# A change to a kernel

A Trainium2 kernel in raw Bass. Each change is traced through the code before it is run; then its result is given, and at the end why.

## The inputs

From the reference program:

~~~python
D_MODEL = 1024
BATCH = 1
SEQ = 1024
DEPTH = 1
HEAD_DIM = 64
D_MIX = D_MODEL
D_ATTN = D_MIX // 2
D_SGU = D_MIX - D_ATTN
N_ATTN_HEADS = D_ATTN // HEAD_DIM
N_SGU_GROUPS = D_SGU // HEAD_DIM
SGU_GROUP_DIM = D_SGU // N_SGU_GROUPS
D_IN_PROJ = 3 * D_ATTN + 2 * D_SGU
DILATED_BRANCHES = ((128, 1), (512, 4), (2048, 16))
SGU_CHUNK = 128
D_FF = 4 * D_MODEL
N_REL_BUCKETS = 32
REL_MAX_DISTANCE = 1024
RMS_EPS = 1e-6
LN_EPS = 1e-5
NEG_INF = -1e30
N_HEADS = 8
N_KV_HEADS = 2
ATTN_WIDTH = N_HEADS * HEAD_DIM
CONV_CH = D_MODEL - ATTN_WIDTH
N_IDX_HEADS = 8
IDX_DIM = 64
TOPK_MAX = 256
CONV_K = 31
D_FF_2 = 4 * D_MODEL
ROPE_THETA = 500000.0
Q_BLOCK = 128
EPS = 1e-6
SPLITS = (ATTN_WIDTH, N_KV_HEADS * HEAD_DIM, N_KV_HEADS * HEAD_DIM,
          N_IDX_HEADS * IDX_DIM, IDX_DIM, N_IDX_HEADS, 2 * CONV_CH)
D_IN = ATTN_WIDTH + 4 * N_KV_HEADS * HEAD_DIM // 2 + N_IDX_HEADS * IDX_DIM + IDX_DIM + N_IDX_HEADS + 2 * CONV_CH
_drawn_inputs = setup_inputs
def setup_inputs(seed=0):
    out = dict(first_inputs(seed))
    for name, value in second_inputs(seed + 1).items():
        if name != "x":
            out[name + "_2"] = value
    return out
def setup_inputs(seed=0):
    import zlib
    import numpy as np
    out = dict(_drawn_inputs(seed))
    spreads = {}
    factors = {'sgu_ln_b': 5.699,
     'b_ada_2': 6.038,
     'g_mix_2': 8.0,
     'conv_b_2': 56.694,
     'conv_norm_g_2': 44.689,
     'conv_norm_b_2': 64.0,
     'g_mlp_2': 8.0,
     'g_final_2': 8.408}
    for name, (base, spread) in spreads.items():
        noise = np.random.default_rng([zlib.crc32(name.encode()), seed]).standard_normal(out[name].shape)
        drawn = base * np.exp(spread * noise) if base else spread * noise
        out[name] = __import__('jax').numpy.asarray(drawn.astype(out[name].dtype))
    for name, factor in factors.items():
        out[name] = (out[name] * factor).astype(out[name].dtype)
    return out
~~~

## The kernel

This version passes the check below. Parts that the changes do not touch are left out, as marked.

~~~python
from contextlib import ExitStack
import numpy as np
import concourse.bass as bass
from concourse import mybir
F32 = mybir.dt.float32
F32R = mybir.dt.float32r
U32 = mybir.dt.uint32
U8 = mybir.dt.uint8
I32 = mybir.dt.int32
ACT = mybir.ActivationFunctionType
ALU = mybir.AluOpType
AX = mybir.AxisListType
P = 128
S = 1024
D = 1024
KT_N = D // P
HALF = 512
NT = S // P
DH = 64
HEADS = 8
ATT = HEADS * DH
D_FF = 4 * D
GROUPS = D_FF // D
TOPK = 256
TOPK_TILE = TOPK // P
CONV_K = 31
# ... lines 27 to 31 left out
RMS_EPS = 1e-6
SGU_EPS = 1e-5
BITS = 31
IN1, N_IN1 = 0, 20
OUT1 = IN1 + N_IN1
FFN1 = OUT1 + 8
IN2, N_IN2 = FFN1 + 16 * GROUPS, 19
OUT2 = IN2 + N_IN2
FFN2 = OUT2 + 8
# ... lines 41 to 57 left out
A_WHI = A_RAW + 8192
A_WLO = A_WHI + 8192
A_XT = A_WLO + 8192
A_XH = A_XT + 32768
A_XL = A_XH + 32768
A_R = A_XL + 32768
N_STRIP = 512
N_TABLE = 2 * S + 2 * N_STRIP
# ... lines 66 to 89 left out
class Tally:
    def __init__(self, sem, n=0):
        self.sem, self.n = sem, n
    def inc(self, ins):
        self.n += 1
        ins.then_inc(self.sem, 1)
    def wait(self, eng, by=0):
        self.n += by
        if self.n > 0:
            eng.wait_ge(self.sem, self.n)
def build(nc, slabs, ada, xT, vecs, lnrow, sgu_wT, rel_bias, positions, consts, hot, outT, dbg=None):
    ctx = ExitStack()
    def at(name, shape, off, dt=F32):
        return nc.alloc_sbuf_tensor_at(name, shape, dt, offset=off)
    def sem(name):
        return ctx.enter_context(nc.semaphore(name))
# ... lines 106 to 108 left out
    freq = cst[:, 4 * P:4 * P + 1]
# ... lines 110 to 116 left out
    whi = [at(f"whi{b}", [P, KT_N, P], A_WHI + 4096 * b, F32R) for b in range(2)]
    wlo = [at(f"wlo{b}", [P, KT_N, P], A_WLO + 4096 * b, F32R) for b in range(2)]
    XT = at("XT", [P, KT_N, S], A_XT)
    XH = at("XH", [P, KT_N, S], A_XH, F32R)
    XL = at("XL", [P, KT_N, S], A_XL, F32R)
    NORM0 = A_R + 32768
    SQ = [at(f"SQ{b}", [P, S], NORM0 + 4096 * b) for b in range(2)]
    SSQ = at("SSQ", [P, S], NORM0 + 8192)
    DG = at("DG", [P, NT, P], NORM0 + 12288)
    HF = [at(f"HF{b}", [P, S], NORM0 + 16384 + 4096 * b) for b in range(2)]
    XRE = at("XRE", [P, 4, S], NORM0 + 24576)
    SQF = [at(f"SQF{b}", [P, S], A_XL + 4096 * b) for b in range(2)]
    SSQF = at("SSQF", [P, S], A_XL + 8192)
    DGF = at("DGF", [P, NT, P], A_XL + 12288)
    ACC = at("ACC", [P, KT_N, S], A_R)
# ... lines 132 to 134 left out
    TT = [at(f"TT{b}", [P, S], A_XT + 4096 * b) for b in range(2)]
# ... lines 136 to 156 left out
    RELU = at("RELU", [P, S], A_R + 65536)
    USQ = at("USQ", [P, S], A_R + 65536 + 4096)
    RBS = at("RBS", [P, S], A_R + 65536 + 4096)
    ADA = [at(f"ADA{b}", [P, KT_N, P], A_R + 65536 + 8192 + 4096 * b) for b in range(2)]
# ... lines 161 to 167 left out
    SC = at("SC", [P, N_SCORE], o); o += 4 * N_SCORE
    MASK01 = at("MASK01", [P, 3 * P], o); o += 4 * 3 * P
    A_COS = o
    COS = at("COS", [P, S], o); o += 4096
    SIN = at("SIN", [P, S], o); o += 4096
# ... lines 173 to 178 stand in the diff
    CUH = at("CUH", [P, S + PAD], A_COS + 12288, F32R)
    CUL = at("CUL", [P, S + PAD], A_COS + 12288 + 4224, F32R)
# ... lines 181 to 194 left out
    o = A_XT
    CU = at("CU", [P, 4, S + PAD], o); o += 16 * (S + PAD)
# ... lines 197 to 203 stand in the diff
    assert o <= A_XH
    MASKR = at("MASKR", [P, 3 * P], A_SIG, F32R)
    MK = [at(f"MK{b}", [P, S], at_b, F32R) for b, at_b in enumerate((A_R + 16384, A_SIG))]
    G = [nc.alloc_psum_tensor(f"G{b}", [P, 2, HALF], F32) for b in range(2)]
    TP = [nc.alloc_psum_tensor(f"TP{b}", [P, 2, HALF], F32) for b in range(2)]
    x_spill = nc.dram_tensor("x_spill", [D, S], F32, kind="Internal").ap()
    tab_spill = nc.dram_tensor("tab_spill", [HEADS * N_TABLE], F32, kind="Internal").ap()
# ... lines 211 to 224 left out
    silc = small("silc", 8)
# ... lines 226 to 239 left out
    hi_ready, lo_ready = sem("hi_ready"), sem("lo_ready")
    slab_done = sem("slab_done")
    psum_free = [sem(f"psum_free{b}") for b in range(2)]
# ... lines 243 to 246 left out
    x_hi, x_split = sem("x_hi"), sem("x_split")
    turned_in, turned, turn_out = sem("turned_in"), sem("turned"), sem("turn_out")
    sq_ready, sq_used = sem("sq_ready"), sem("sq_used")
# ... lines 250 to 263 left out
    sums2_out, inverse2_ready, att2_scaled = sem("sums2_out"), sem("inverse2_ready"), sem("att2_scaled")
    consts_ready, ones2_set = sem("consts_ready"), sem("ones2_set")
# ... lines 266 to 271 stand in the diff
    xre_loaded = [sem(f"xre_loaded{b}") for b in range(4)]
    xt_ready = sem("xt_ready")
    spilled, x_back = sem("spilled"), sem("x_back")
    usq_ready, u_hi, u_split = sem("usq_ready"), sem("u_hi"), sem("u_split")
    ada_loaded = [sem(f"ada_loaded{b}") for b in range(2)]
    ada_prod, ada_red, mod_col, mod_ready = sem("ada_prod"), sem("ada_red"), sem("mod_col"), sem("mod_ready")
    silc_ready = sem("silc_ready")
    pos_loaded, angle_ready, rope_ready = sem("pos_loaded"), sem("angle_ready"), sem("rope_ready")
# ... lines 280 to 292 left out
    Gf, TPf = [flat(t) for t in G], [flat(t) for t in TP]
    UNITS2 = [(i, r) for i in range(NT) for r in ((0, 1) if i < NT - 1 else (1, 0))]
    STEPS = [(u, c) for u, (i, r) in enumerate(UNITS2) for c in range(i + 1)]
    last_step = [max(n for n, (v, _) in enumerate(STEPS) if v == u) for u in range(len(UNITS2))]
# ... lines 297 to 329 left out
    def far_keys(back, tile):
        c, a = divmod(tile, 2)
        first = S - 1 - c - 4 * (P * a + P - 1)
# ... lines 333 to 350 left out
    def slabs_of(eng, g0, first, last, body):
        pairs = (last - first) // 2
        if pairs >= 2:
            with eng.Fori(0, pairs) as t:
                for j in range(2):
                    g = g0 + first + j
                    body(t * 2 + (first + j), t * 2 + g, g % 2, t + g // 2)
            first += 2 * pairs
        for m in range(first, last):
            g = g0 + m
            body(m, g, g % 2, g // 2)
# ... lines 362 to 380 left out
    def _(pool):
# ... lines 382 to 389 left out
        def load_bias(h):
            src = bass.AP(tensor=tab_spill.tensor, offset=h * N_TABLE + S - 896 - (P - 1),
                          ap=[[1, P], [1, 1920]])
            pool.dma_start(BIAS[h % 2][:, :], src).then_inc(bias_loaded[h % 2], 16)
        def load_strips(h):
            src = bass.AP(tensor=tab_spill.tensor, offset=h * N_TABLE + 2 * S, ap=[[1, P], [N_STRIP, 2], [1, 384]])
# ... lines 396 to 458 left out
        pool.wait_ge(xt_ready, KT_N)
        pool.dma_start(spill_v, XT[:, :, :]).then_inc(spilled, 16)
        def ada_load(a, b):
            pool.dma_start(ADA[b][:, :, :].rearrange("p k n -> p (k n)"),
                           ada[bass.ds(a, 1), :, :].rearrange("a p n -> p (a n)")
                           if not isinstance(a, int) else ada[a, :, :]).then_inc(ada_loaded[b], 16)
        pool.wait_ge(x_split, 24)
# ... lines 466 to 478 stand in the diff
                               silc[:, :].unsqueeze(2).broadcast_to([P, KT_N, P]), ALU.mult).then_inc(ada_prod, 1)
        pool.wait_ge(spilled, 16)
        pool.wait_ge(slab_done, 1 + IN2)
        residual_tiles(spill_v)
        pool.wait_ge(xt_ready, 2 * KT_N)
# ... lines 484 to 490 stand in the diff
        for c in (0, 2):
            pool.affine_select(out=MASK01[:, c * P:(c + 1) * P], in_=MASK01[:, c * P:(c + 1) * P], compare_op=ALU.is_ge,
                               fill=-FAR, base=0, pattern=[[-1, P]], channel_multiplier=1).then_inc(mask01, 1)
        pool.wait_ge(roped, 1)
        pool.dma_start(KI[DH:P, :], KI[0:DH, :]).then_inc(ki_doubled, 16)
        for n, i in enumerate(range(TOPK_TILE, NT)):
            pool.wait_ge(idx_added, HEADS * (n + 1))
# ... lines 498 to 504 left out
        for c in range(8):
            first, n = 4 * c, min(4, CONV_K - 4 * c)
# ... lines 507 to 539 left out
    def _(act):
        aseq = Tally(act_seq)
        t_sqi, t_squ = Tally(sq_ready), Tally(sq_used)
        t_var, t_root = Tally(var_ready), Tally(root_ready)
        t_hf = Tally(hf_ready)
        def hi(g, b, h):
            act.wait_ge(raw_loaded[b], h * 16 + 16)
            if not (isinstance(g, int) and g < 2):
                act.wait_ge(slab_done, g)
            act.activation(whi[b][:, :, :].rearrange("p k n -> p (k n)"), raw[b][:, :], ACT.Copy).then_inc(hi_ready, 1)
        def hi_next(g, b, h):
            hi(g + 1, 1 - b, h + (1 if b else 0))
        def square(k, src, wait, sq=SQ):
# ... lines 553 to 556 left out
        def squares(src, wait):
            for k in range(KT_N):
                square(k, src, wait(k))
        def norm_root():
            t_var.wait(act, 1)
            t_root.inc(act.activation(root[:, :], var[:, :], ACT.Sqrt))
        def splits(n, dst, bias=None, func=ACT.Identity, scale=None):
            for k in range(n):
                t_hf.wait(act, 1)
                act.activation(XH[:, dst + k, :], HF[k % 2][:, :], ACT.Identity,
# ... lines 567 to 572 stand in the diff
        act.activation(cwh[:, :], vec[:, VCOL["conv_w"]:VCOL["conv_w"] + 2 * CONV_K], ACT.Copy).then_inc(cw_hi, 1)
        act.activation(silc[:, :], vec[:, VCOL["c"]:VCOL["c"] + 8], ACT.Silu).then_inc(silc_ready, 1)
        splits(KT_N, 0)
        def to_qk(dst, scale, off):
            def body(m, g, b, h):
                hi_next(g, b, h)
                act.wait_ge(slab_done, g + 2)
                act.activation(dst[:, bass.ds(m + (-off), 1), :].rearrange("p a t -> p (a t)")
                               if not isinstance(m, int) else dst[:, m - off, :],
                               Gf[b], ACT.Copy, scale=scale).then_inc(psum_free[b], 1)
# ... lines 583 to 589 stand in the diff
                act.activation(TT[b][:, :], Gf[b], func).then_inc(psum_free[b], 1)
            return body
        slabs_of(act, IN1, 0, 2, to_tt(ACT.Gelu_apprx_tanh, 0))
        slabs_of(act, IN1, 2, 8, to_tt(ACT.Gelu_apprx_tanh, 0))
        for m in range(4):
            g = IN1 + S_Q1 + m
            hi_next(g, g % 2, g // 2)
            act.wait_ge(slab_done, g + 2)
# ... lines 598 to 644 left out
        def dilated_attention():
# ... lines 646 to 650 left out
            for n in range(NT * HEADS):
                h, d = divmod(n, NT)
                if d == 4 and h + 1 < HEADS:
                    guard_row(h + 1)
                act.wait_ge(st_taken, n + 1)
# ... lines 656 to 661 stand in the diff
                    sums_copy(h - 1)
                if d == 3 and h:
# ... lines 664 to 672 left out
        def turned_hi(k0, n, base):
            for k in range(n):
                act.wait_ge(turned, base + k + 1)
                act.activation(XH[:, k0 + k, :], TPf[(base + k) % 2], ACT.Copy).then_inc(x_hi, 1)
        act.wait_ge(slab_done, 1 + OUT1)
# ... lines 678 to 680 left out
        for k in range(2, 4):
            act.wait_ge(st_ready, NT * HEADS)
            attended(k)
# ... lines 684 to 712 stand in the diff
                            act.wait_ge(usq_ready, u + 1)
                            act.activation(RELU[:, :], Gf[b], ACT.Relu).then_inc(psum_free[b], 1)
                        act.wait_ge(usq_ready, u + 2)
# ... lines 716 to 738 stand in the diff
                hi_next(g, g % 2, g // 2)
            act.wait_ge(slab_done, g + 2)
            for s, v in waits:
                act.wait_ge(s, v)
            act.activation(dst, Gf[g % 2], func, scale=scale).then_inc(psum_free[g % 2], 1)
# ... lines 744 to 838 left out
        for n in range(len(STEPS)):
# ... lines 840 to 842 left out
            act.activation(PT2[n % 4][:, :], G[0][:, n % 2, :], ACT.Exp, scale=-1.0).then_inc(p2_ready, 1)
# ... lines 844 to 847 left out
            if c == 0 and 2 <= u + 1 < len(UNITS2):
                shift(u + 1)
# ... lines 850 to 855 stand in the diff
            if last_step[u] + PV_BEHIND >= len(STEPS):
                sums_inverse(u)
        act.wait_ge(att2_scaled, 2 * len(UNITS2))
        for k in range(4):
            act.activation(XH[:, k, :], QT2[:, k, :], ACT.Copy).then_inc(x_hi, 1)
        norm_root()
        for j in range(4):
            t_hf.wait(act, 1)
            if j >= 2:
                act.wait_ge(x_split, 36 + j - 1)
            act.activation(HC[j % 2][:, :], YC[:, j, :], ACT.Silu, scale=V("conv_g", j),
                           bias=V("conv_nb", j)).then_inc(act_seq, 1)
            aseq.n += 1
# ... lines 869 to 874 stand in the diff
        norm_root()
    @block.tensor
    def _(pe):
        t_sq, t_stat = Tally(sq_used), Tally(stat_ready)
        t_diag, t_spread = Tally(diag_ready), Tally(spread_ready)
        def product(g, b, h, xh, xl, fresh=None, base=0, before_last=None, order=range(KT_N)):
            pe.wait_ge(lo_ready, g + 1)
            pe.wait_ge(psum_free[b], h + 1)
            for at_k, k in enumerate(order):
                if fresh is not None:
                    pe.wait_ge(fresh, base + at_k + 1)
                if before_last and at_k == KT_N - 1:
                    before_last()
                for n, (w, x) in enumerate(((whi, xh), (whi, xl), (wlo, xh))):
                    for half in range(2):
# ... lines 890 to 895 stand in the diff
        def norm_stat(tiles, ssq, out=TP[1]):
            t_sq.wait(pe, tiles)
            for t in range(NT):
                last = pe.matmul(out[:, 0, t:t + 1], ssq[:, t * P:(t + 1) * P], ones[:, 0:1], start=True, stop=True)
            t_stat.inc(last)
        def norm_spread(dg):
            t_diag.wait(pe, 1)
# ... lines 903 to 906 left out
        def norm(tiles=KT_N, ssq=SSQ, dg=DG):
            norm_stat(tiles, ssq)
            norm_spread(dg)
        pe.wait_ge(params_loaded, 32)
        pe.wait_ge(hot_loaded, 32)
        for c in range(N_TABLE // HALF):
            last = pe.matmul((G[0], G[1], TP[0])[c // 2][0:HEADS, c % 2, :], RB[0:33, :], HOT[0:33, c * HALF:(c + 1) * HALF],
                             start=True, stop=True)
        last.then_inc(tab_made, 1)
# ... lines 916 to 922 stand in the diff
                pe.wait_ge(turn_out, n + (-1))
            for t in range(NT):
                last = pe.transpose(TP[par][:, t // 4, (t % 4) * P:(t % 4 + 1) * P], TT[b][:, t * P:(t + 1) * P], ident)
            last.then_inc(turned, 1)
        def with_turn(n0):
            def body(m, g, b, h):
# ... lines 929 to 935 stand in the diff
            product(IN1 + m, m % 2, m // 2, XH, XL)
# ... lines 937 to 947 left out
        def turn_values(j):
            g = IN1 + S_V1 + j
            pe.wait_ge(psum_free[g % 2], g // 2 + 2)
            for which, keys in ((1, near_keys), (0, far_keys)):
                par = 1 - which
                pe.wait_ge(turn_out, 8 + 2 * j + par - 1)
                for t in range(NT):
                    src = keys(TT[g % 2], t)
# ... lines 956 to 962 left out
        def turn_mixed(src, n, base, xbase, between=None):
# ... lines 964 to 1035 left out
        def dilated_attention():
# ... lines 1037 to 1051 left out
            for n in range(NT * HEADS + PV_BEHIND):
# ... lines 1053 to 1055 left out
                if p % NT == 0 and p <= NT * HEADS:
                    guard_row(p // NT - 1)
                if n >= PV_BEHIND:
                    weighted_values(n - PV_BEHIND)
# ... lines 1060 to 1067 stand in the diff
                pe.wait_ge(ada_red, grp * 12 + (a + 1))
                col = grp * 12 + a
                pe.matmul(TP[1][:, 1, col:col + 1] if isinstance(col, int) else TP[1][:, 1, bass.ds(col, 1)], RED[a % 2][:, :], ones[:, 0:1],
                          start=True, stop=True).then_inc(mod_col, 1)
            def group(grp, m0=0):
                for m in range(m0, 16):
                    g, b = g0 + m, (g0 + m) % 2
                    up = m < 8
                    product(grp * 16 + g, b, grp * 8 + g // 2, XH if up else UH, XL if up else UL,
# ... lines 1077 to 1091 stand in the diff
        norm(KT_N, SSQF, DGF)
        norm()
        def swap_pairs(m):
            g = IN2 + m
            pe.wait_ge(psum_free[g % 2], g // 2 + 2)
            if m:
                pe.wait_ge(roped, m)
            for half in range(2):
                last = pe.matmul(TP[0][:, half, :], swap, T2[m % 2][:, half * HALF:(half + 1) * HALF],
                                 start=True, stop=True)
# ... lines 1102 to 1108 stand in the diff
                for t in range(NT):
                    last = pe.transpose(TP[1][:, 0, t * 8:t * 8 + 8], T2[0][DH:DH + 8, t * P:(t + 1) * P],
# ... lines 1111 to 1209 left out
        def sparse_attention():
# ... lines 1211 to 1217 left out
            for n in range(len(STEPS) + PV_BEHIND):
# ... lines 1219 to 1228 left out
                if n == last_step[len(UNITS2) - 2] + PV_BEHIND:
                    conv_means()
                if n == len(STEPS) + PV_BEHIND - 1:
# ... lines 1232 to 1239 stand in the diff
    @block.vector
    def _(dve):
        d = Tally(dve_seq)
        t_sq, t_squ = Tally(sq_ready), Tally(sq_used)
# ... lines 1244 to 1246 left out
        def seq(ins):
            d.inc(ins)
            d.wait(dve)
# ... lines 1250 to 1252 left out
        def lo(g, b):
            dve.wait_ge(hi_ready, g + 1)
            dve.tensor_tensor(wlo[b][:, :, :].rearrange("p k n -> p (k n)"), raw[b][:, :],
                              whi[b][:, :, :].bitcast(F32).rearrange("p k n -> p (k n)"), ALU.subtract).then_inc(lo_ready, 1)
        def add_square(k, sq=SQ, ssq=SSQ):
# ... lines 1258 to 1260 left out
            else:
                t_squ.wait(dve)
                t_squ.inc(dve.tensor_tensor(ssq[:, :], ssq[:, :], sq[k % 2][:, :], ALU.add))
        def reciprocal_root():
            t_root.wait(dve, 1)
            seq(dve.reciprocal(y0[:, :], root[:, :]))
            seq(dve.tensor_tensor(aa[:, :], y0[:, :], y0[:, :], ALU.mult))
# ... lines 1268 to 1276 stand in the diff
            reciprocal_root()
            t_diag.inc(dve.tensor_tensor(dg[:, :, :], ident.unsqueeze(1).broadcast_to([P, NT, P]),
                                         rstd[:, :].unsqueeze(2).broadcast_to([P, NT, P]), ALU.mult))
            t_spread.wait(dve, 1)
        def split_norm(scale, bias, base):
            def low(k):
                dve.wait_ge(x_hi, base + k + 1)
# ... lines 1284 to 1298 left out
        def residual(src, gain, n0, behind=None):
            for k in range(KT_N):
                seq(dve.scalar_tensor_tensor(out=src[:, k, :], in0=src[:, k, :], scalar=gain(k), in1=TPf[0],
                                             op0=ALU.mult, op1=ALU.mult))
                dve.wait_ge(xre_loaded[k % 4], 16 * (n0 + k // 4 + 1))
# ... lines 1304 to 1308 left out
        dve.wait_ge(tab_made, 1)
        for b, made in enumerate((Gf[0], Gf[1], TPf[0])):
# ... lines 1311 to 1316 stand in the diff
        def only_lo(m, g, b, h):
            lo(g + 1, 1 - b)
# ... lines 1319 to 1336 left out
        def sgu_affine(r, op):
            last = dve.tensor_tensor(NAT[:, 1, :, :], NAT[:, 1, :, :],
# ... lines 1339 to 1343 left out
        def gate(g):
            dve.wait_ge(mixed_mm, g + 1)
            z = NAT[:, 0, :, g * DH:(g + 1) * DH]
            dve.scalar_tensor_tensor(out=z, in0=TP[g % 2][:, 0, :].rearrange("p (n c) -> p n c", n=NT),
                                     scalar=V("sgu_b", g), in1=z, op0=ALU.add, op1=ALU.mult).then_inc(gated, 1)
        def turned_values(j):
            for which in (1, 0):
# ... lines 1351 to 1357 stand in the diff
                sgu_norm()
                dve.wait_ge(sgu_loaded, 48)
# ... lines 1360 to 1374 left out
        def turned_lo(k0, n, base, xbase, between=None):
# ... lines 1376 to 1394 left out
        def biased(n):
# ... lines 1396 to 1403 left out
            dve.tensor_tensor(split(PT[n % 4][:, :]), split(G[n % 4 // 2][:, n % 2, :]), strip(h, d), ALU.subtract).then_inc(st_taken, 1)
        def dilated_attention():
# ... lines 1406 to 1409 left out
                guard(p)
            for n in range(NT * HEADS):
# ... lines 1412 to 1417 stand in the diff
            dve.wait_ge(x_hi, 12 + k + 1)
            if k == 2:
                dve.wait_ge(att_scaled, HEADS)
# ... lines 1421 to 1445 stand in the diff
                        dve.wait_ge(ada_prod, grp * 12 + (a + 1))
                        dve.wait_ge(mod_col, grp * 12 + (a + 1))
                        dve.tensor_reduce(RED[a % 2][:, :], ADA[a % 2][:, :, :].rearrange("p k n -> p n k"), AX.X,
# ... lines 1449 to 1455 stand in the diff
                                dve.wait_ge(u_split, u)
                            dve.scalar_tensor_tensor(out=RELU[:, :], in0=Gf[b], scalar=0.0, in1=RBS[:, :], op0=ALU.max,
                                                     op1=ALU.mult).then_inc(psum_free[b], 1)
                        else:
                            dve.wait_ge(psum_free[b], grp * 8 + (g // 2 + 2))
                            if m:
                                dve.wait_ge(u_split, u)
                            dve.tensor_tensor(USQ[:, :], RELU[:, :], RELU[:, :], ALU.mult).then_inc(usq_ready, 1)
                        dve.wait_ge(usq_ready, u + 2)
                        dve.wait_ge(u_hi, u + 1)
                        dve.tensor_tensor(UL[:, m, :], (USQ if which else RELU)[:, :], UH[:, m, :].bitcast(F32),
                                          ALU.subtract).then_inc(u_split, 1)
                    else:
                        dve.wait_ge(slab_done, grp * 16 + (g + 2))
                        if first:
                            if m == 8:
                                dve.wait_ge(spilled, 16)
                            ins = dve.tensor_copy(XT[:, m - 8, :], Gf[b])
                        else:
                            ins = dve.scalar_tensor_tensor(out=XT[:, m - 8, :], in0=Gf[b], scalar=scale(m - 8),
                                                           in1=XT[:, m - 8, :], op0=ALU.mult, op1=ALU.add)
# ... lines 1477 to 1485 stand in the diff
        dve.wait_ge(mod_col, 50)
        seq(dve.tensor_tensor(mod[:, :], TP[1][:, 1, 0:48], vec[:, VCOL["b_ada"]:VCOL["b_ada"] + 48], ALU.add))
        for r, name in enumerate(("g_mix", "g_mlp")):
# ... lines 1489 to 1516 stand in the diff
            dve.wait_ge(swapped, m + 1)
            dve.tensor_tensor(T1[:, :], T2[m % 2][:, :], COS[:, :], ALU.mult)
            seq(dve.tensor_tensor(dst, TPf[0], SIN[:, :], ALU.mult))
            dve.tensor_tensor(dst, dst, T1[:, :], ALU.add).then_inc(roped, 1)
# ... lines 1521 to 1540 left out
        tiles = [(n, i, SC[:, score_at(i):score_at(i + 1)]) for n, i in enumerate(range(TOPK_TILE, NT))]
# ... lines 1542 to 1658 left out
        def conv_taps(first, end):
            for k in range(first, end):
                j, tap = dve_taps[k]
                w = V("conv_w", j * CONV_K + tap)
                src = CU[:, j, tap:tap + S]
# ... lines 1664 to 1666 left out
                else:
                    dve.wait_ge(dve_seq, tap_done[j])
                    ins = dve.scalar_tensor_tensor(out=YC[:, j, :], in0=src, scalar=w, in1=YC[:, j, :], op0=ALU.mult,
# ... lines 1670 to 1675 left out
        for u in range(-MIN_AHEAD, len(UNITS2)):
# ... lines 1677 to 1683 left out
                    conv_taps(done + taps * j // 4, done + taps * (j + 1) // 4)
            else:
# ... lines 1686 to 1691 stand in the diff
                                     op1=ALU.add).then_inc(conv_centred, 1)
        for j in range(4):
# ... lines 1694 to 1696 left out
        for k in range(4):
            dve.wait_ge(x_hi, 32 + k + 1)
            dve.tensor_tensor(XL[:, k, :], QT2[:, k, :], XH[:, k, :].bitcast(F32), ALU.subtract).then_inc(x_split, 1)
        norm(ATT, RMS_EPS, 4, SQ2, SSQ2, DG2, first=4, stat=G[1])
        for j in range(4):
            t_hf.inc(dve.tensor_tensor(YC[:, j, :], YC[:, j, :], TPf[0], ALU.mult))
        for j in range(4):
            dve.wait_ge(x_hi, 36 + j + 1)
            dve.tensor_tensor(XL[:, 4 + j, :], HC[j % 2][:, :], XH[:, 4 + j, :].bitcast(F32), ALU.subtract).then_inc(x_split, 1)
# ... lines 1706 to 1718 stand in the diff
        for k in range(KT_N):
            t_hf.inc(dve.scalar_tensor_tensor(out=XT[:, k, :], in0=XT[:, k, :], scalar=V("g_final", k), in1=TPf[0],
# ... lines 1721 to 1729 left out
def kernel(**inputs):
# ... lines 1731 to 1734 left out
    one, pair = P, DH
# ... lines 1736 to 1758 left out
    for base in range(0, P, DH):
# ... lines 1760 to 1783 left out
~~~

## The check

Each version is built for the chip and then run in the instruction-level simulator with its race detector on. The run must end, and the outputs must be finite and agree with the reference within bounds. A version can fail by a data race, a semaphore race, a deadlock, NaN or inf, wrong values, a read of memory that it has not written, or a refusal by the build. The simulator fills memory that was never written with NaN and refuses most reads of bytes that still belong to an earlier tile.

## Change 1, to the kernel above

~~~diff
--- before.py
+++ after.py
@@ -173,6 +173,9 @@
     T2 = [at(f"T2_{b}", [P, S], o + 4096 * b) for b in range(2)]; o += 8192
     T1 = at("T1", [P, S], o); o += 4096
     assert o <= nc.sbuf_usable_end
+    ANG = [at(f"ANG{b}", [P, S], A_XH + 4096 * b) for b in range(2)]
+    TURN, ROUND = at("TURN", [P, S], A_XH + 8192), at("ROUND", [P, S], A_XH + 12288)
+    POSI = at("POSI", [P, S], A_XH + 16384, I32)
     M2 = [at(f"M2_{r}", [P, 4, S], A_XH + 16384 * r, F32R) for r in range(2)]
     KS2 = [at(f"KS2_{r}", [P, S], A_COS + 4096 * r, F32R) for r in range(2)]
     KL2 = [at(f"KL2_{r}", [P, S], at_r, F32R) for r, at_r in enumerate((A_COS + 8192, A_XL + 24576))]
@@ -197,7 +200,7 @@
     SIG = at("SIG", [P, S], o); A_SIG = o; o += 4096
     JUNK = at("JUNK", [P, 2, S], o, U8); JUNK2 = at("JUNK2", [P, S], o, mybir.dt.bfloat16); o += 2 * S
     DGM_LAST = [at(f"DGM_LAST{b}", [P, 4, P], o + 4096 * b, F32R) for b in range(2)]
-    TK1 = at("TK1", [P, S], o); POSI = at("POSI", [P, S], o, I32); o += 4096
+    TK1 = at("TK1", [P, S], o); o += 4096
     TK2 = at("TK2", [P, S], o); o += 4096
     UNIT = at("UNIT", [P, P], o, F32R); o += 512
     MINUS = at("MINUS", [P, P], o, F32R); o += 512
@@ -266,6 +269,7 @@
     cw_hi, cw_lo, cu_hi, cu_lo = sem("cw_hi"), sem("cw_lo"), sem("cu_hi"), sem("cu_lo")
     diag0_ready, diag1_ready, conv_used, conv_out = sem("diag0_ready"), sem("diag1_ready"), sem("conv_used"), sem("conv_out")
     masks_made = sem("masks_made")
+    first_scaled = sem("first_scaled")
     stack_hi, stack_lo = sem("stack_hi"), sem("stack_lo")
     mixed_ready, mixed_mm, gated = sem("mixed_ready"), sem("mixed_mm"), sem("gated")
     dve_seq, act_seq, pool_seq = sem("dve_seq"), sem("act_seq"), sem("pool_seq")
@@ -466,13 +470,21 @@
         pool.wait_ge(silc_ready, 1)
         ada_load(0, 0)
         ada_load(1, 1)
-        with pool.Fori(0, 23) as t:
+        with pool.Fori(0, 22) as t:
             for b in range(2):
                 pool.wait_ge(ada_loaded[b], t * 16 + 16)
                 pool.tensor_tensor(ADA[b][:, :, :], ADA[b][:, :, :],
                                    silc[:, :].unsqueeze(2).broadcast_to([P, KT_N, P]), ALU.mult).then_inc(ada_prod, 1)
                 pool.wait_ge(ada_red, t * 2 + (1 + b))
                 ada_load(t * 2 + (2 + b), b)
+        pool.wait_ge(slab_done, 1 + IN2 - 8)
+        pool.dma_start(POSI[:, :], positions.broadcast_to([P, S])).then_inc(pos_loaded, 16)
+        for b in range(2):
+            pool.wait_ge(ada_loaded[b], 16 * 23)
+            pool.tensor_tensor(ADA[b][:, :, :], ADA[b][:, :, :],
+                               silc[:, :].unsqueeze(2).broadcast_to([P, KT_N, P]), ALU.mult).then_inc(ada_prod, 1)
+            pool.wait_ge(ada_red, 45 + b)
+            ada_load(46 + b, b)
         for b in range(2):
             pool.wait_ge(ada_loaded[b], 16 * 24)
             pool.tensor_tensor(ADA[b][:, :, :], ADA[b][:, :, :],
@@ -484,7 +496,6 @@
         pool.dma_start(spill_v, XT[:, :, :]).then_inc(spilled, 16)
         pool.wait_ge(x_split, 32)
         pool.wait_ge(spilled, 32)
-        pool.dma_start(POSI[:, :], positions.broadcast_to([P, S])).then_inc(pos_loaded, 16)
         pool.memset(CU[:, :, 0:PAD], 0.0).then_inc(pool_seq, 1); pseq.n += 1
         pool.memset(MASK01[:, :], 0.0).then_inc(pool_seq, 1); pseq.n += 1
         pseq.wait(pool)
@@ -567,6 +578,7 @@
                                bias=bias(k) if bias else 0.0).then_inc(x_hi, 1)
         act.wait_ge(params_loaded, 32)
         hi(0, 0, 0)
+        hi(1, 1, 0)
         squares(XT, lambda k: (x_loaded, 16 * KT_N))
         norm_root()
         act.wait_ge(params_loaded, 32)
@@ -583,7 +595,8 @@
             return body
         def to_tt(func, n0):
             def body(m, g, b, h):
-                hi_next(g, b, h)
+                if not (isinstance(m, int) and m == n0):
+                    hi_next(g, b, h)
                 act.wait_ge(slab_done, g + 2)
                 if not (isinstance(m, int) and m - n0 < 2):
                     act.wait_ge(turned, m + (-n0 - 1))
@@ -656,6 +669,8 @@
                 act.activation(PT[n % 4][:, :], PT[n % 4][:, :], ACT.Exp).then_inc(pt_ready, 1)
                 if n in (10, 26):
                     round_pair(n // 16 + 2)
+                if n == 40:
+                    hi_next(OUT1, OUT1 % 2, OUT1 // 2)
                 if d == 1 and 1 <= h < HEADS - 1:
                     operands(h + 1)
                 if d == 2 and h:
@@ -684,29 +699,37 @@
         def out_squares(g0, src):
             for m in range(8):
                 g = g0 + m
-                hi_next(g, g % 2, g // 2)
                 if m:
+                    hi_next(g, g % 2, g // 2)
                     square(m - 1, src, taken(g - 1))
             square(7, src, taken(g))
         out_squares(OUT1, ACC)
+        hi_next(FFN1, FFN1 % 2, FFN1 // 2)
         norm_root()
-        hi_next(FFN1, FFN1 % 2, FFN1 // 2)
         for k in range(KT_N):
             act.wait_ge(xt_ready, k + 1)
             act.activation(XH[:, k, :], XT[:, k, :], ACT.Identity, scale=V("g_pre_ffn", k), bias=0.0).then_inc(x_hi, 1)
-        squares(XT, lambda k: (xt_ready, 1 + k))
+            t_sqi.inc(act.activation(ACC[:, k, :], XT[:, k, :], ACT.Square))
+        for m in range(2):
+            g = FFN1 + m
+            act.wait_ge(slab_done, g + 2)
+            act.activation(HF[m][:, :], Gf[g % 2], ACT.Relu).then_inc(psum_free[g % 2], 1)
+            hi(g + 2, g % 2, g // 2 + 1)
         norm_root()
         def ffn(g0, which):
             def group(grp, last=False):
                 for m in range(16):
                     g, b = g0 + m, (g0 + m) % 2
                     h = grp * 8 + g // 2
-                    if not (which == 0 and isinstance(grp, int) and grp == 0 and m == 0):
+                    if not (isinstance(grp, int) and grp == 0 and m < (1 if which else 3)):
                         hi(grp * 16 + (g + 1), 1 - b, h + (1 if b else 0))
                     if m < 8:
                         u = grp * 8 + (32 * which + m)
                         if which == 0:
-                            act.wait_ge(psum_free[b], grp * 8 + (g // 2 + 2))
+                            if isinstance(grp, int) and grp == 0 and m < 2:
+                                act.wait_ge(first_scaled, m + 1)
+                            else:
+                                act.wait_ge(psum_free[b], grp * 8 + (g // 2 + 2))
                             act.activation(RELU[:, :], RELU[:, :], ACT.Square).then_inc(usq_ready, 1)
                         else:
                             act.wait_ge(slab_done, grp * 16 + (g + 2))
@@ -716,23 +739,24 @@
                         act.activation(UH[:, m, :], (USQ if which else RELU)[:, :], ACT.Copy).then_inc(u_hi, 1)
                     elif last and m > 8:
                         square(m - 9, XT, taken(grp * 16 + g - 1), SQF)
-            if which == 0:
-                group(0)
-            with act.Fori(1 - which, GROUPS - 1) as grp:
+            group(0)
+            with act.Fori(1, GROUPS - 1) as grp:
                 group(grp)
             group(GROUPS - 1, last=True)
+            if which == 0:
+                hi_next(IN2, IN2 % 2, IN2 // 2)
             square(7, XT, taken(g0 + 16 * GROUPS - 1), SQF)
         ffn(FFN1, 0)
         norm_root()
         act.wait_ge(slab_done, 1 + IN2)
         squares(XT, lambda k: (xt_ready, 1 + KT_N + k))
         norm_root()
+        act.wait_ge(angle_ready, 2)
+        for tab, angle in zip((COS, SIN), ANG):
+            act.activation(tab[:, :], angle[:, :], ACT.Sin).then_inc(rope_ready, 1)
+        act.wait_ge(rope_ready, 2)
         act.wait_ge(mod_ready, 1)
         splits(KT_N, 0, lambda k: mod[:, k:k + 1])
-        hi_next(IN2, IN2 % 2, IN2 // 2)
-        for tab in (COS, SIN):
-            act.wait_ge(angle_ready, 1 if tab is COS else 2)
-            act.activation(tab[:, :], tab[:, :], ACT.Sin).then_inc(rope_ready, 1)
         def step(m, func=ACT.Copy, scale=1.0, dst=None, waits=()):
             g = IN2 + m
             if m:
@@ -850,6 +874,8 @@
             make_diagonals(taps1_by(n + 4))
             if n == last_step[len(UNITS2) - 2] + 1:
                 conv_result(1, Gf[1])
+            if n == last_step[7]:
+                hi_next(OUT2, OUT2 % 2, OUT2 // 2)
             if n >= len(STEPS) - 4:
                 conv_square(n - len(STEPS) + 4)
         for u in range(len(UNITS2)):
@@ -869,6 +895,7 @@
             aseq.wait(act)
             act.activation(XH[:, 4 + j, :], HC[j % 2][:, :], ACT.Copy).then_inc(x_hi, 1)
         out_squares(OUT2, XT)
+        hi_next(FFN2, FFN2 % 2, FFN2 // 2)
         norm_root()
         splits(KT_N, 0, lambda k: mod[:, 24 + k:25 + k])
         ffn(FFN2, 1)
@@ -890,6 +917,20 @@
                         last = pe.matmul(G[b][:, half, :], w[b][:, k, :], x[:, k, half * HALF:(half + 1) * HALF],
                                          start=(at_k == 0 and n == 0), stop=(at_k == KT_N - 1 and n == 2))
             last.then_inc(slab_done, 1)
+        def product_pair(g, xh, xl, fresh, base, order=range(KT_N)):
+            pe.wait_ge(lo_ready, g + 2)
+            for one in (g, g + 1):
+                pe.wait_ge(psum_free[one % 2], one // 2 + 1)
+            for at_k, k in enumerate(order):
+                pe.wait_ge(fresh, base + at_k + 1)
+                for one in (g, g + 1):
+                    b = one % 2
+                    for n, (w, x) in enumerate(((whi, xh), (whi, xl), (wlo, xh))):
+                        for half in range(2):
+                            last = pe.matmul(G[b][:, half, :], w[b][:, k, :], x[:, k, half * HALF:(half + 1) * HALF],
+                                             start=(at_k == 0 and n == 0), stop=(at_k == KT_N - 1 and n == 2))
+                    if at_k == KT_N - 1:
+                        last.then_inc(slab_done, 1)
         def idle_products(n, k):
             for _ in range(n):
                 pe.matmul(TP[1][:, 1, :], XH[:, k, 0:P], XH[:, k, 0:HALF], start=True, stop=True)
@@ -916,7 +957,7 @@
         pe.wait_ge(tab_copied, 1)
         norm()
         x1 = lambda m, g, b, h: product(g, b, h, XH, XL)
-        product(IN1, 0, 0, XH, XL, x_split, 0)
+        product_pair(IN1, XH, XL, x_split, 0)
         def turn(b, h, n, par):
             pe.wait_ge(psum_free[b], h + 2)
             if not (isinstance(n, int) and n < 2):
@@ -929,7 +970,8 @@
                 product(g, b, h, XH, XL)
                 turn(1 - b, h + (0 if b else -1), m + (-1 - n0), 1 - b)
             return body
-        slabs_of(pe, IN1, 1, 3, with_turn(0))
+        turn(0, 0, 0, 0)
+        slabs_of(pe, IN1, 2, 3, with_turn(0))
         slabs_of(pe, IN1, 3, 9, with_turn(0))
         slabs_of(pe, IN1, 9, 13, x1)
         for m in range(13, 17):
@@ -1060,8 +1102,8 @@
                 if p < NT * HEADS:
                     guard(p)
         dilated_attention()
-        product(OUT1, OUT1 % 2, OUT1 // 2, XH, XL, x_split, 8, order=(4, 5, 6, 7, 0, 1, 2, 3))
-        slabs_of(pe, OUT1, 1, 8, x1)
+        product_pair(OUT1, XH, XL, x_split, 8, order=(4, 5, 6, 7, 0, 1, 2, 3))
+        slabs_of(pe, OUT1, 2, 8, x1)
         norm()
         def ffn(g0, which, xbase):
             def ada_sum(grp, a):
@@ -1077,15 +1119,20 @@
                             *((x_split, xbase) if m == 0 else (u_split, grp * 8 + 32 * which) if m == 8 else ()))
                     if which == 0 and (up or m % 2):
                         a = m if up else 8 + (m - 8) // 2
-                        for late in range(m0 if m == m0 else 0):
-                            ada_sum(grp, late)
+                        if m0 and m == m0:
+                            ada_sum(grp, m0 - 1)
                         ada_sum(grp, a)
+            product_pair(g0, XH, XL, x_split, xbase)
             if which == 0:
-                product(g0, g0 % 2, g0 // 2, XH, XL, x_split, xbase)
-                product(g0 + 1, (g0 + 1) % 2, (g0 + 1) // 2, XH, XL, before_last=lambda: norm_stat(KT_N, SSQ))
+                product(g0 + 2, g0 % 2, g0 // 2 + 1, XH, XL, before_last=lambda: norm_stat(KT_N, SSQ))
                 norm_spread(DG)
+                product(g0 + 3, (g0 + 3) % 2, (g0 + 3) // 2, XH, XL)
+                for a in range(3):
+                    ada_sum(0, a)
+                group(0, 4)
+            else:
                 group(0, 2)
-            with pe.Fori(1 - which, GROUPS - 1) as grp:
+            with pe.Fori(1, GROUPS - 1) as grp:
                 group(grp)
             group(GROUPS - 1)
         ffn(FFN1, 0, 16)
@@ -1102,7 +1149,10 @@
             last.then_inc(swapped, 1)
         for m in range(5):
             g = IN2 + m
-            product(g, g % 2, g // 2, XH, XL, *((x_split, 24) if m == 0 else ()))
+            if m == 0:
+                product_pair(IN2, XH, XL, x_split, 24)
+            elif m > 1:
+                product(g, g % 2, g // 2, XH, XL)
             if m:
                 swap_pairs(m - 1)
             if m == 1:
@@ -1232,8 +1282,8 @@
                     norm_stat(4, SSQ2, G[1])
         sparse_attention()
         norm_spread(DG2)
-        product(OUT2, OUT2 % 2, OUT2 // 2, XH, XL, x_split, 32)
-        slabs_of(pe, OUT2, 1, 8, x1)
+        product_pair(OUT2, XH, XL, x_split, 32)
+        slabs_of(pe, OUT2, 2, 8, x1)
         norm()
         ffn(FFN2, 1, 40)
         norm(KT_N, SSQF, DGF)
@@ -1268,9 +1318,11 @@
             seq(dve.tensor_tensor(aa[:, :], aa[:, :], var[:, :], ALU.mult))
             seq(dve.tensor_scalar(aa[:, :], aa[:, :], -0.5, 1.5, ALU.mult, ALU.add))
             seq(dve.tensor_tensor(rstd[:, :], y0[:, :], aa[:, :], ALU.mult))
-        def norm(width, eps, tiles=KT_N, sq=SQ, ssq=SSQ, dg=DG, first=0, stat=TP[1]):
+        def norm(width, eps, tiles=KT_N, sq=SQ, ssq=SSQ, dg=DG, first=0, stat=TP[1], between=None):
             for k in range(first, tiles):
                 add_square(k, sq, ssq)
+            if between:
+                between()
             t_stat.wait(dve, 1)
             t_var.inc(dve.tensor_scalar(var[:, :], stat[:, 0, 0:NT], 1.0 / width, eps, ALU.mult, ALU.add))
             t_var.wait(dve)
@@ -1311,6 +1363,7 @@
             last = dve.tensor_scalar(TAB[0:HEADS, b * S:(b + 1) * S], made[0:HEADS, :], -1.0, None, ALU.mult)
         last.then_inc(tab_copied, 1)
         lo(0, 0)
+        lo(1, 1)
         norm(D, RMS_EPS)
         dve.wait_ge(tab_stored, 16)
         split_norm(lambda k: V("g_pre_mix", k), None, 0)
@@ -1351,7 +1404,8 @@
                 dve.wait_ge(turned, 8 + 2 * j + 2 - which)
                 dve.tensor_copy(VV[:, which * NT:(which + 1) * NT, j * P:(j + 1) * P], TPf[1 - which].rearrange("p (t c) -> p t c", t=NT)).then_inc(turn_out, 1)
         for m in range(20):
-            lo(IN1 + m + 1, (m + 1) % 2)
+            if m:
+                lo(IN1 + m + 1, (m + 1) % 2)
             if 2 <= m < 10:
                 turned_tile(m - 2)
             if m == 10:
@@ -1412,6 +1466,8 @@
                 biased(n)
                 if n + GUARD_AHEAD < NT * HEADS:
                     guard(n + GUARD_AHEAD)
+                if n == NT * HEADS - 6:
+                    lo(OUT1 + 1, (OUT1 + 1) % 2)
         dilated_attention()
         dve.wait_ge(pt_used, NT * HEADS)
         for k in range(4):
@@ -1421,25 +1477,56 @@
             dve.tensor_tensor(XL[:, k, :], ATTN[k], XH[:, k, :].bitcast(F32), ALU.subtract).then_inc(x_split, 1)
         for m in range(8):
             g = OUT1 + m
-            lo(g + 1, (g + 1) % 2)
+            if m:
+                lo(g + 1, (g + 1) % 2)
             dve.wait_ge(slab_done, g + 2)
             dve.tensor_copy(ACC[:, m, :], Gf[g % 2]).then_inc(psum_free[g % 2], 1)
             if m:
                 add_square(m - 1)
-        norm(D, RMS_EPS, first=7)
-        lo(FFN1 + 1, (FFN1 + 1) % 2)
+        norm(D, RMS_EPS, first=7, between=lambda: lo(FFN1 + 1, (FFN1 + 1) % 2))
         def low_scaled(k):
             dve.wait_ge(x_hi, 16 + k + 1)
             dve.scalar_tensor_tensor(out=XL[:, k, :], in0=XT[:, k, :], scalar=V("g_pre_ffn", k),
                                      in1=XH[:, k, :].bitcast(F32), op0=ALU.mult, op1=ALU.subtract).then_inc(x_split, 1)
         residual(ACC, lambda k: V("g_post_mix", k), 0, low_scaled)
-        norm(D, RMS_EPS)
+        t_sq.wait(dve, 2)
+        dve.tensor_tensor(SSQ[:, :], ACC[:, 0, :], ACC[:, 1, :], ALU.add).then_inc(sq_used, 2)
+        t_squ.n += 2
+        for k in range(2, KT_N):
+            if k == 4:
+                lo(FFN1 + 2, FFN1 % 2)
+            t_sq.wait(dve, 1)
+            t_squ.wait(dve)
+            t_squ.inc(dve.tensor_tensor(SSQ[:, :], SSQ[:, :], ACC[:, k, :], ALU.add))
+        norm(D, RMS_EPS, first=KT_N, between=lambda: lo(FFN1 + 3, (FFN1 + 1) % 2))
         seq(dve.tensor_copy(RBS[:, :], TPf[0]))
+        MAGIC = 1.5 * 2.0 ** 23
+        C1 = 6.28125
+        C2 = float(np.float32(round((2 * np.pi - C1) * 2 ** 21) / 2 ** 21))
+        C3 = float(2 * np.pi - C1 - C2)
+        def angles(m):
+            if m == 9:
+                dve.wait_ge(pos_loaded, 16)
+                seq(dve.tensor_scalar(TURN[:, :], POSI[:, :], freq, None, ALU.mult))
+            if m in (9, 12):
+                quarter = 0.25 if m == 9 else 0.0
+                seq(dve.tensor_scalar(ROUND[:, :], TURN[:, :], float(1 / (2 * np.pi)), quarter, ALU.mult, ALU.add))
+                seq(dve.tensor_scalar(ROUND[:, :], ROUND[:, :], MAGIC, MAGIC, ALU.add, ALU.subtract))
+            if m in (10, 13):
+                src, tab = TURN, ANG[m // 13]
+                for c in (C1, C2, C3):
+                    seq(dve.scalar_tensor_tensor(out=tab[:, :], in0=ROUND[:, :], scalar=-c, in1=src[:, :], op0=ALU.mult,
+                                                 op1=ALU.add))
+                    src = tab
+            if m in (11, 14):
+                quarter, tab = (0.25, ANG[0]) if m == 11 else (0.0, ANG[1])
+                seq(dve.tensor_scalar(tab[:, :], tab[:, :], float(2 * np.pi * quarter), 3.1415925, ALU.add, ALU.min))
+                dve.tensor_scalar(tab[:, :], tab[:, :], -3.1415925, None, ALU.max).then_inc(angle_ready, 1)
         def ffn(g0, which, scale):
             def group(grp, first=False, last=False):
                 for m in range(16):
                     g, b = g0 + m, (g0 + m) % 2
-                    if not (first and m == 0):
+                    if not (isinstance(grp, int) and grp == 0 and m < (1 if which else 3)):
                         lo(grp * 16 + (g + 1), 1 - b)
                     if which == 0 and (m < 8 or m % 2):
                         a = m if m < 8 else 8 + (m - 8) // 2
@@ -1449,7 +1536,12 @@
                                           ALU.add).then_inc(ada_red, 1)
                     if m < 8:
                         u = grp * 8 + (32 * which + m)
-                        if which == 0:
+                        if which == 0 and first and m < 2:
+                            dve.wait_ge(psum_free[b], g // 2 + 2)
+                            if m:
+                                dve.wait_ge(u_split, u)
+                            dve.tensor_tensor(RELU[:, :], HF[m][:, :], RBS[:, :], ALU.mult).then_inc(first_scaled, 1)
+                        elif which == 0:
                             dve.wait_ge(slab_done, grp * 16 + (g + 2))
                             dve.wait_ge(usq_ready, u + 1)
                             if m:
@@ -1477,9 +1569,10 @@
                         ins.then_inc(psum_free[b], 1)
                         if last and m > 8:
                             add_square(m - 9, SQF, SSQF)
-            if which == 0:
-                group(0, first=True)
-            with dve.Fori(1 - which, GROUPS - 1) as grp:
+                        if last and which == 0:
+                            angles(m)
+            group(0, first=(which == 0))
+            with dve.Fori(1, GROUPS - 1) as grp:
                 group(grp)
             group(GROUPS - 1, last=True)
         ffn(FFN1, 0, lambda k: 1.0)
@@ -1489,28 +1582,11 @@
             last = dve.scalar_tensor_tensor(out=scl[:, 8 * r:8 * r + 8], in0=mod[:, 24 * r + 8:24 * r + 16], scalar=1.0,
                                             in1=vec[:, VCOL[name]:VCOL[name] + 8], op0=ALU.add, op1=ALU.mult)
         last.then_inc(mod_ready, 1)
-        norm(D, RMS_EPS, KT_N, SQF, SSQF, DGF, first=7)
+        norm(D, RMS_EPS, KT_N, SQF, SSQF, DGF, first=7, between=lambda: lo(IN2 + 1, (IN2 + 1) % 2))
         residual(XT, lambda k: V("g_post_ffn", k), 2)
         norm(D, RMS_EPS)
         dve.wait_ge(mod_ready, 1)
         split_norm(lambda k: scl[:, k:k + 1], lambda k: mod[:, k:k + 1], 24)
-        lo(IN2 + 1, (IN2 + 1) % 2)
-        dve.wait_ge(pos_loaded, 16)
-        seq(dve.tensor_scalar(T1[:, :], POSI[:, :], freq, None, ALU.mult))
-        MAGIC = 1.5 * 2.0 ** 23
-        C1 = 6.28125
-        C2 = float(np.float32(round((2 * np.pi - C1) * 2 ** 21) / 2 ** 21))
-        C3 = float(2 * np.pi - C1 - C2)
-        for tab, quarter in ((COS, 0.25), (SIN, 0.0)):
-            seq(dve.tensor_scalar(TK2[:, :], T1[:, :], float(1 / (2 * np.pi)), quarter, ALU.mult, ALU.add))
-            seq(dve.tensor_scalar(TK2[:, :], TK2[:, :], MAGIC, MAGIC, ALU.add, ALU.subtract))
-            src = T1
-            for c in (C1, C2, C3):
-                seq(dve.scalar_tensor_tensor(out=tab[:, :], in0=TK2[:, :], scalar=-c, in1=src[:, :], op0=ALU.mult,
-                                             op1=ALU.add))
-                src = tab
-            seq(dve.tensor_scalar(tab[:, :], tab[:, :], float(2 * np.pi * quarter), 3.1415925, ALU.add, ALU.min))
-            dve.tensor_scalar(tab[:, :], tab[:, :], -3.1415925, None, ALU.max).then_inc(angle_ready, 1)
         def rope(m, dst):
             if m == 0:
                 dve.wait_ge(rope_ready, 2)
@@ -1686,6 +1762,7 @@
                 conv_taps(done, done + taps)
             if u == -1:
                 conv_low(1)
+        lo(OUT2 + 1, (OUT2 + 1) % 2)
         dve.wait_ge(conv_mean, 1)
         for j in range(4):
             dve.scalar_tensor_tensor(out=YC[:, j, :], in0=TPf[0], scalar=-1.0 / ATT, in1=YC[:, j, :], op0=ALU.mult,
@@ -1706,13 +1783,14 @@
         dve.wait_ge(x_back, 16)
         for m in range(8):
             g = OUT2 + m
-            lo(g + 1, (g + 1) % 2)
+            if m:
+                lo(g + 1, (g + 1) % 2)
             dve.wait_ge(slab_done, g + 2)
             dve.scalar_tensor_tensor(out=XT[:, m, :], in0=Gf[g % 2], scalar=mod[:, 16 + m:17 + m], in1=XT[:, m, :],
                                      op0=ALU.mult, op1=ALU.add).then_inc(psum_free[g % 2], 1)
             if m:
                 add_square(m - 1)
-        norm(D, RMS_EPS, first=7)
+        norm(D, RMS_EPS, first=7, between=lambda: lo(FFN2 + 1, (FFN2 + 1) % 2))
         split_norm(lambda k: scl[:, 8 + k:9 + k], lambda k: mod[:, 24 + k:25 + k], 40)
         ffn(FFN2, 1, lambda k: mod[:, 40 + k:41 + k])
         norm(D, RMS_EPS, KT_N, SQF, SSQF, DGF, first=7)
~~~

### Trace

1. Hunks in order.
- Allocation: ANG, TURN, ROUND and POSI go over XH tiles 0 to 4; POSI leaves the TK1 slot.
- New semaphore `first_scaled`.
- Pool: the ADA loop is cut to 22 trips, then the POSI load and a peeled trip.
- ACT: `hi(1, 1, 0)` early, early second-slab `hi` calls, squares into ACC, slabs 28 and 29 into HF, FFN group 0 peeled, Sin moved before `splits`.
- PE: `product_pair` on G[0] and G[1] at IN1, OUT1, FFN1, IN2, OUT2, FFN2.
- DVE: matching `lo` moves, `between`, a hand-made SSQ sum, HF times RBS, and `angles` in the last FFN1 group.

2. Counting base. `act.wait_ge(slab_done, g + 2)` precedes the read of slab g, and `hi` waits `slab_done` g before overwriting the weights of g-2. Both fit a count that starts at 1. A product waits `psum_free` h+1 with h = g//2, so that starts at 1 as well.

3. IN1. ACT issues hi 0 and 1; DVE issues lo 0 and 1; the pair waits `lo_ready` 2 and `psum_free` 1 on both. ACT m=0 skips `hi_next`; m=1 does hi(2), waiting slab_done 2 (slab 0). DVE skips lo at m=0 and gives lo(2) at m=1. PE then turns slab 0 with `turn(0, 0, 0, 0)`, and trip m=2 gives turn(1, 0, 1, 1), as the old m=1 and m=2 trips would. The two accumulations use different banks: each `G[b][:, half, :]` is one 2 KiB bank with its own start. The PSUM page ties the clear to a bank and quadrant, so neither clears the other. Could `m == n0` skip a `hi` in another user of `to_tt`? The printed uses have n0 = 0; lines 598 to 644 are left out.

4. OUT1 = 20. ACT at n=40 does hi(21, 1, 10): raw_loaded[1] 176 is the eleventh odd slab, and slab_done 21 means slab 19. DVE lo(21) at n=58 waits hi_ready 22, long reached. G[1] is now written earlier: are its scores consumed? PE finishes `weighted_values` through n=63 first, and those probabilities come from ACT after `st_taken`; DVE runs in order, so the score reads are over. The body of `weighted_values` is left out. Epilogue: ACT m=1 hi(22) to m=7 hi(28), then hi(29); DVE lo(22) to lo(28), then lo(29) in `between`, placed after add_square(7). Counts match.

5. FFN1 start, g0 = 28. The pair waits lo_ready 30 and psum_free 15 on both. ACT writes ACC[k] only after `xt_ready` k+1, which follows DVE's last read of ACC[k] in `residual`. HF[0] and HF[1] lie at A_R+49152 to 57344, clear of ACC and XRE. hi(30, 0, 15) and hi(31, 1, 15) need raw_loaded 256, the sixteenth load of each side.
DVE sums ACC[0] and ACC[1] with an increment of 2, then six more, so `sq_used` gains the 8 that `norm_stat(KT_N, SSQ)` expects. The Trainium skill says compute semaphores step by 1; whether the builder refuses a 2 is not shown, and the count itself is right. ACT's side of `square` (lines 553 to 556) is left out, so whether its `t_squ` tally needs advancing past these 8 cannot be read.

6. Cycle check there. DVE stops at lo(30) for hi_ready 31, which needs slab 28; the pair needs x_split 24, finished in `residual`, where `low_scaled` runs behind each tile. lo(31) needs only slab 29. PE product(30) stops before its last tile for sq_used, which DVE gives without PE. The spread waits the diagonal, and ACT's root comes after both HF copies. Product(31) waits psum_free[1] 16, incremented by HF[1]. The loop closes without a cycle.

7. Group 0. DVE m=0: psum_free[0] 16, RELU = HF[0]*RBS, first_scaled 1; ACT squares it. At m=1 `u_split` 1 orders the old reads of RELU, since the subtract waited `u_hi`. At m=2 usual code returns: usq_ready 3 is one start plus two squares. Both engines skip m<3 for hi and lo, and m=3 gives slab 32.
PE runs ada_sum 0, 1, 2, then product(32), ada_sum 3 and 4. DVE's reduce a=2 waits mod_col 3, from ada_sum 0, issued before product(32); lo(32) precedes reduce 3, which needs mod_col 4 from ada_sum 1. No cycle. UH and UL addresses are left out; over ACC and HF, the writes of UH follow first_scaled, later than DVE's sums.

8. Pool. The loop covers products 0 to 43 and loads through 45. It then waits slab_done 85, that is slab 83, group 3 m=7: the last up slab reading XH. Only then is POSI loaded into XH tile 4. Does DVE starve? Products 44 and 45 are needed at m=9 and m=11, after slab 83. ada_loaded 16*23 is index 44 or 45; ada_red 45+b guards load 46+b; the final wait 16*24 matches. No hang.

9. `angles`: m=9 waits pos_loaded and writes TURN, then ROUND; m=10 ANG[10//13 = 0]; m=11 clamp; m=12 ROUND again; m=13 ANG[1]; m=14 clamp. angle_ready reaches 2. Every dependent DVE step goes through `seq`; the last `max` follows a `seq`. All bytes are in XH, idle because down products read UH. ACT's Sin waits angle_ready 2, and rope_ready 2 precedes `splits`, which overwrites XH.

10. COS and SIN are now written before `splits` still uses HF. Could COS cover HF? The start offset (lines 161 to 167) is left out. The block ends with COS, SIN, T2 and T1, 20480 bytes under `assert o <= nc.sbuf_usable_end`; that does not prove it is past A_R+57344. Overlap with XRE, RELU or ADA would be ordered, because ACT's squares waited xt_ready 16 after their last readers. No conflict is shown.

11. IN2 = 92: hi(93) waits slab 91, lo(93) sits in `between`, and the pair waits lo_ready 94; m=1 only swaps. PE's swap of m=0 waits ACT's T2 copy. ACT's `step(0)` has no `hi_next`, `step(1)` gives hi(94): consistent.

12. OUT2 = 111 is odd. The pair uses b = 1 then 0, waits psum_free[1] 56 and [0] 57, as the separate products did. hi(112, 0, 56) needs load 57 and slab 110, and DVE's lo(112) waits hi_ready 113. G[0] scores are gone by the last PV product. FFN2 = 119: hi(120), lo(120); both engines skip m=0, PE resumes at m=2, and the Fori now begins at 1 with group 0 peeled everywhere. `first` is False there, so XT accumulates rather than being replaced.

13. No fault follows from the printed lines. The riskiest new access is POSI and ANG over XH, closed by `pool.wait_ge(slab_done, 1 + IN2 - 8)` and by ACT's wait on `rope_ready`. What remains is unseen: ACT's `square` tally (a race if it lags), the placement of COS, and the increment of 2. The forecast is a pass with that doubt.

Verdict before the run: it passes the check (chance of passing: 69 in 100).

### Result

The version passed the check. It also gave the right result on a Trainium2 chip.

## Why change 1 passed

A near version failed with a data race:

~~~text
RaceCondition: Single-core race (core 0)
WRITE(COS_121) without proper synchronization with prior op WRITE(XRE_66) that updates xre_loaded1 to 48, but this WRITE only waited on xre_loaded1 >= 32. The prior op is SDMA packets on SWDGE queue 0 (qPoolDynamic) engines 0,1,2,3,4,5,6,7,8,9,10,11,12,13,14,15 (#113 on engine 0).
Prior Instruction I-462 :  PL DMACopy out=[dt.float32@XRE_66_set+1024:[[4096, 128], [1, 1024]]] in=[dt.float32@x_spill_set+131072:[[1024, 128], [1, 1024]]] queue=qPoolDynamic mode=Copy oob_is_err=True cce_op=AluOpType.bypass single_packet=False ant_dge_precooked=False  update:S[xre_loaded1]+=16
[cut]
~~~

From that version to this one:

~~~diff
--- before.py
+++ after.py
@@ -750,9 +750,10 @@
         norm_root()
         act.wait_ge(slab_done, 1 + IN2)
+        squares(XT, lambda k: (xt_ready, 1 + KT_N + k))
+        norm_root()
         act.wait_ge(angle_ready, 2)
         for tab, angle in zip((COS, SIN), ANG):
             act.activation(tab[:, :], angle[:, :], ACT.Sin).then_inc(rope_ready, 1)
-        squares(XT, lambda k: (xt_ready, 1 + KT_N + k))
-        norm_root()
+        act.wait_ge(rope_ready, 2)
         act.wait_ge(mod_ready, 1)
         splits(KT_N, 0, lambda k: mod[:, k:k + 1])
~~~

The riskiest place is the moved Sin block, because COS shares bytes with XRE. The near version's message names the pair: the write of COS by `act.activation(tab[:, :], angle[:, :], ACT.Sin)` against the Pool DMA into `XRE_66_set+1024`, tile 1 of XRE. That load raises `xre_loaded1` to 48; the COS write was ordered only after 32.

There the Sin came after `norm_root()` and the waits on `slab_done` and `angle_ready`, and none of these follows the second residual's x loads. Here `squares(XT, lambda k: (xt_ready, 1 + KT_N + k))` comes first on ACT and waits `xt_ready` 9 to 16. DVE's second residual call, with n0 = 2, waits `xre_loaded[k % 4]` at 48 for k = 0 to 3 and 64 for k = 4 to 7. So `xt_ready` 16 carries all eight loads, and the reads of them, before Sin writes. The increments of `xt_ready` are in left-out lines.

The rule comes from the message: a write into bytes that an earlier DMA writes must be ordered after that DMA's completion, which its full count proves. The DMA page agrees that data has landed only at the full count.

The same diff adds `act.wait_ge(rope_ready, 2)`, which holds the XH writes of `splits` until Sin has read ANG. The message does not concern it; its absence alone is not run.

The trace in hindsight. The forecast was right. Step 10 decided it: "ACT's squares waited xt_ready 16 after their last readers" is the ordering that the near version lacked. Step 13 ranked POSI and ANG over XH above it.

Step 6, "which DVE gives without PE", is false: `lo(FFN1 + 2, FFN1 % 2)` stands inside the sum at k = 4 and waits for `hi_ready` 31, hence PE's slab 28. The pair finishes slab 28 before product(30), so no cycle follows. Step 11, "m=1 only swaps", is false too: the printed `if m == 1:` leads into a `pe.transpose` of `T2[0]`, which the change leaves as it was.

Steps 3, 4, 5, 7 and 10 leaned partly on left-out lines. The pass settles the increment of 2 and the `square` tally. The message settles step 10's question: 4096 bytes of COS meeting XRE tile 1, at A_R+61440, must start above A_R+57344, where HF ends.

To carry over. When a table computation is moved earlier onto bytes that DMA loads also use, check that the writer's engine has waited on something that follows the last load's full count and its readers, not merely on its own inputs.
